# A change to a kernel

A Trainium2 kernel in raw Bass. Each change is traced through the code before it is run; then its result is given, and at the end why.

## The inputs

From the reference program:

~~~python
D_MODEL = 2048
BATCH = 1
SEQ = 256
DEPTH = 1
DEC_BATCH = 8
DEC_SEQ = 8
PAST_LEN = 1024
PAGE_SIZE = 128
HEAD_DIM = 64
RW_WIDTH = D_MODEL // 2
RW_HEADS = RW_WIDTH // HEAD_DIM
AT_WIDTH = D_MODEL - RW_WIDTH
AT_HEADS = AT_WIDTH // HEAD_DIM
MIX_WIDTH = RW_WIDTH + AT_WIDTH
DECAY_LORA = 64
ICLR_LORA = 64
GATE_LORA = 128
GN_EPS = 64e-5
IDX_HEADS = 16
IDX_DIM = 64
TOPK_MAX = 256
Q_BLOCK = 128
N_BUCKETS = 32
MAX_DISTANCE = 128
MEM_TOKENS = 256
X_HEADS = 4
X_HEAD_DIM = 128
X_WIDTH = X_HEADS * X_HEAD_DIM
N_GROUPS = 4
EXPERTS_PER_GROUP = 8
N_EXPERTS = N_GROUPS * EXPERTS_PER_GROUP
TOP_K_EXPERT = 2
D_EXPERT = 512
MOE_BLOCK = 64
NORM_EPS = 1e-6
RW_SPLITS = [RW_WIDTH, 2 * RW_WIDTH, 3 * RW_WIDTH, 3 * RW_WIDTH + DECAY_LORA, 3 * RW_WIDTH + DECAY_LORA + ICLR_LORA]
RW_PROJ = 3 * RW_WIDTH + DECAY_LORA + ICLR_LORA + GATE_LORA
AT_PROJ = 3 * AT_WIDTH + IDX_HEADS * IDX_DIM + IDX_DIM + IDX_HEADS
PROJ_WIDTH = RW_PROJ + AT_PROJ
~~~

The reference program's inputs, by name, type and shape:

~~~text
x_prompt: float32 [1, 256, 2048]
x_sample: float32 [8, 8, 2048]
mem_prompt: float32 [1, 256, 2048]
cache_k: float32 [1, 80, 128, 16, 64]
cache_v: float32 [1, 80, 128, 16, 64]
cache_idx_k: float32 [1, 80, 128, 64]
page_table: int32 [8, 8]
state_wkv: float32 [1, 8, 16, 64, 64]
state_shift: float32 [1, 8, 3328]
cache_mem_k: float32 [1, 8, 256, 4, 128]
cache_mem_v: float32 [1, 8, 256, 4, 128]
g_mix: float32 [1, 2048]
w_in: float32 [1, 2048, 7504]
mu_shift: float32 [1, 3328]
rw_w0: float32 [1, 1024]
rw_w2: float32 [1, 64, 1024]
rw_a0: float32 [1, 1024]
rw_a2: float32 [1, 64, 1024]
rw_g2: float32 [1, 128, 1024]
rw_kk: float32 [1, 1024]
rw_ka: float32 [1, 1024]
rw_rk: float32 [1, 16, 64]
rw_ln_g: float32 [1, 1024]
rw_ln_b: float32 [1, 1024]
w_out: float32 [1, 2048, 2048]
g_cross: float32 [1, 2048]
g_mem: float32 [1, 2048]
w_cq: float32 [1, 2048, 512]
w_ck: float32 [1, 2048, 512]
w_cv: float32 [1, 2048, 512]
w_co: float32 [1, 512, 2048]
g_ffn: float32 [1, 2048]
w_rg: float32 [1, 2048, 4]
b_rg: float32 [1, 4]
w_re: float32 [1, 2048, 32]
b_re: float32 [1, 32]
w_e1: float32 [1, 32, 2048, 512]
w_e3: float32 [1, 32, 2048, 512]
w_e2: float32 [1, 32, 512, 2048]
rel_bias: float32 [32, 16]
g_final: float32 [2048]
~~~

## The kernel

This version passes the check below. Parts that the changes do not touch are left out, as marked.

~~~python
import math
from contextlib import ExitStack
import numpy as np
import concourse.bass as bass
from concourse import mybir
F32 = mybir.dt.float32
I32 = mybir.dt.int32
ALU = mybir.AluOpType
ACT = mybir.ActivationFunctionType
AXX = mybir.AxisListType.X
P = 128
D = 2048
KT = D // P
SP_, SS = 256, 64
TOK = SP_ + SS
# ... lines 16 to 19 left out
HP = NH // 2
RWT = 26
# ... lines 22 to 26 left out
CH = 512
CP, CS = 16, 8
# ... lines 29 to 31 left out
XW, XH, MEM = 512, 4, 256
# ... lines 33 to 47 left out
def consts():
# ... lines 49 to 66 left out
    where, at, parts = {}, 0, []
    for n, a in cols:
        a = a.reshape(P, -1).astype(np.float32)
        where[n] = (at, a.shape[1])
        at += a.shape[1]
# ... lines 72 to 84 left out
    at, parts = 0, []
    for n, a in [("cn", cn), ("cns", pad(cns)), ("rep", pad(rep)), ("reph", reph), ("dqq", dqq), ("iota", p[:, None])]:
        a = a.reshape(P, -1).astype(np.float32)
        where[n] = (at, a.shape[1])
        at += a.shape[1]
        parts.append(a)
    out["c_dsa"] = np.ascontiguousarray(np.concatenate(parts, 1))
    at, parts = 0, []
    for n, a in [("ones", np.ones((P, P))), ("upto", p[:, None] <= p[None, :]), ("iota_slots", np.broadcast_to(np.arange(SLOTS), (P, SLOTS)))]:
        a = a.reshape(P, -1).astype(np.float32)
        where[n] = (at, a.shape[1])
        at += a.shape[1]
# ... lines 97 to 108 left out
def view(flat, at, *dims, rows=P):
    letters = "abcdef"[:len(dims)]
    z = flat[0:rows, at:at + math.prod(dims)]
    return z.rearrange(f"p ({' '.join(letters)}) -> p {' '.join(letters)}", **dict(zip(letters[1:], dims[1:]))) if len(dims) > 1 else z
def build(nc, I, O, C):
    st = ExitStack()
    with st:
        def keep(name, shape, dt=F32):
            return st.enter_context(nc.sbuf_tensor(name, shape, dt))
        sems = Semaphores(nc, st)
        sem, pool_dma_sem = sems.new, sems.of_pool_dma
        bank = [st.enter_context(nc.psum_tensor(f"bank{i}", [P, 512], F32)) for i in range(8)]
# ... lines 121 to 124 left out
        fr = keep("fr", [P, RWT, TOK])
        x1 = keep("x1", [P, 3, D])
        xf = x1[:, :, :].rearrange("p t d -> p (t d)")
        ph = (nc, pool_dma_sem, sem, bank, cm, cw, pcol, prm, fr)
        rev_d = nc.dram_tensor("rev_d", (NH, REV), F32, kind="Internal").ap()
        tp_d = nc.dram_tensor("tp_d", (NH, P, 3 * P), F32, kind="Internal").ap()
        bs_d = nc.dram_tensor("bs_d", (NH, T, KEYS), F32, kind="Internal").ap()
        ao_d = nc.dram_tensor("ao_d", (P, HP, TOK), F32, kind="Internal").ap()
        mkv_d = nc.dram_tensor("mkv_d", (2, P, 2, XW), F32, kind="Internal").ap()
        with ExitStack() as work_scope:
            work = work_scope.enter_context(nc.sbuf_tensor("work", [P, 16384], F32))
            wf = work[:, :]
# ... lines 137 to 143 stand in the diff
                     "pti": al("pti", [1, DB * NPG], I32), "nms": al("nms", [SS, KEYS]), "aos": al("aos", [P, HP, SS]), "ss": al("ss", [P, DB, RWT]), **A}
                S["ht"] = al("ht", [P, KT, TOK])
                wproj = al("w", [P, 2, KT, PCH])
                S.update(vtp=view(xf, 0, 2, AT), aop=view(xf, 2048, HP, SP_), ikw=view(xf, 5632, 3, 80), fa=view(wf, 0, ATT, TOK), ik2=view(wf, 10560, TOK),
                         iqs=view(wf, 10880, DB, HP, 2, T), wts=view(wf, 11904, 576), nm=view(wf, 12480, 2, SP_))
                S["ki"] = fr[:, 13:, :].rearrange("p n c -> p (n c)")[:, 0:DB * NPG * HD].rearrange("p (b n d) -> p b n d", b=DB, n=NPG)
                pj = Projection(sems, bank, wproj, S["ht"], S["fa"], fr, I["w_in"][0].rearrange("(kt p) n -> p kt n", p=P))
                project(ph, I, C, pj, rev_d, tp_d, bs_d, S)
                sems.clear()
                dsa_select(ph, I, O, pj, rev_d, tp_d, bs_d, S)
                sems.clear()
                dsa_prompt(ph, I, O, pj, tp_d, ao_d, S)
                sems.clear()
                sample_attention(ph, I, O, C, pj, bs_d, ao_d, S)
                sems.clear()
            with ExitStack() as tmp:
                al = lambda n, s, d=F32: tmp.enter_context(nc.sbuf_tensor(n, s, d))
                R = {"t": [al(f"t{i}", [P, HP, TOK])[:, :, :] for i in range(1, 7)] + [al("ar", [P, 2, HP, TOK])], **A}
# ... lines 162 to 170 stand in the diff
                S = {"mk": al("mk", [P, 2, XW]), "mv": al("mv", [P, 2, XW]), "mkt": al("mkt", [P, XH, MEM]), "qt": al("qt", [P, XH, TOK]),
                     "ckk": al("ckk", [P, 4, 2, XW]), **A}
                mix_out(ph, I, O, mkv_d, S)
                sems.clear()
                cross(ph, I, O, S)
                sems.clear()
        with ExitStack() as tmp:
            al = lambda n, s, d=F32: tmp.enter_context(nc.sbuf_tensor(n, s, d))
            S = {"x1": x1, "hn": al("hn", [P, 3, D]), "cmo": al("cmo", [P, CONSTS["c_moe"].shape[1]]), "c_moe": C["c_moe"],
                 "gates": al("gates", [P, 3, NE]), "slot": al("slot", [P, 3, NE]), "rounds": al("rounds", [P, 1], I32),
                 "gx": al("gx", [P, KT]), "w": al("wexp", [P, RING, 2, 4 * DE]), "s_w": [sems.lasting(f"wexp_in{i}") for i in range(RING)]}
            route(ph, I, S)
            sems.clear()
            experts(ph, I, S)
            sems.clear()
            finish(ph, I, O, S)
class Semaphores:
# ... lines 188 to 193 left out
    def lasting(self, name):
        return self.kept.enter_context(self.nc.semaphore(name))
# ... lines 196 to 212 left out
def norm_to_features(ph, tag, x, sizes, gain, ht, wait_x, tb, scratch, out=None, by_row=False):
    nc, pool_dma_sem, sem, bank, cm, cw, pcol, prm, fr = ph
# ... lines 215 to 235 left out
    def dve(v):
        for t, m in enumerate(sizes):
            v.wait_ge(ssq, t + 1)
            v.tensor_scalar(stats[:m, 1, t:t + 1], stats[:m, 0, t:t + 1], 1.0 / D, EPS, ALU.mult, ALU.add).then_inc(msq, 1)
# ... lines 240 to 242 left out
        for t, m in enumerate(sizes):
            for q in range(KT // 4):
                v.wait_ge(tpm, 4 * t + q + 1)
                v.tensor_tensor(ht[:, 4 * q:4 * q + 4, 128 * t:128 * t + m],
# ... lines 247 to 261 left out
PCH = 256
IQ0, K0, V0, Q0 = 1, 9, 17, 25
FILL_SELECT, FILL_PROMPT, FILL_PROMPT0 = KT * (ATT - K0), 112, 16
class Projection:
    def __init__(self, sems, bank, w, ht, fa, fr, win):
        self.bank, self.w, self.ht, self.win = bank, w, ht, win
        self.s_w = [sems.lasting("win0_in"), sems.lasting("win1_in")]
        self.made, self.taken = sems.lasting("f_made"), sems.lasting("f_taken")
# ... lines 270 to 281 left out
    def load(self, sp, upto):
        while self.sp_at < min(upto, len(self.cols)):
# ... lines 284 to 287 left out
            sp.dma_start(self.w[:, c % 2, :, 0:width], self.win[:, :, col:col + width]).then_inc(self.s_w[c % 2], 16)
            self.sp_at += 1
    def multiply(self, e, count):
        for _ in range(count):
# ... lines 292 to 294 left out
            if k == 0:
                e.wait_ge(self.s_w[c % 2], 16 * (c // 2 + 1))
# ... lines 297 to 310 left out
def project(ph, I, C, pj, rev_d, tp_d, bs_d, S):
    nc, pool_dma_sem, sem, bank, cm, cw, pcol, prm, fr = ph
    ht, ss, cd, pti, ki, ci = S["ht"], S["ss"], S["cd"], S["pti"], S["ki"], I["cache_idx_k"][0]
# ... lines 314 to 323 left out
    s_c, s_x, s_prin = sem("consts_in"), [sem(f"x_in{t}") for t in range(3)], (pool_dma_sem("params_in_pool"), sem("params_in_act"))
# ... lines 325 to 328 left out
    act_n, dve_n, pe_n, (tpr, nt) = norm_to_features(
        ph, "mix", x, [m for _, m in TILES], gain, ht, lambda e, t: e.wait_ge(s_x[t], 16), (6, 7), (junk, stats))
    def load_params(eng, names, s_):
        for name in names:
            r0, k = PRM[name]
            src = (I[name][0] if name != "rw_rk" else I[name][0].rearrange("h d -> (h d)")).rearrange("(r p) -> r p", p=P)
            eng.dma_start(prin[r0 % P:r0 % P + k, r0 // P, :], src).then_inc(s_, 16)
# ... lines 336 to 340 left out
    with nc.Block() as block:
        @block.sync
        def _(sp):
            for t, (t0, m) in enumerate(TILES):
                src = I["x_prompt"][0] if t < 2 else I["x_sample"].rearrange("b t d -> (b t) d")
                sp.dma_start(x[:m, t, :], src[t0 % SP_:t0 % SP_ + m, :]).then_inc(s_x[t], 16)
                if t == 0:
                    sp.dma_start(cm[:, :], C["c_main"]).then_inc(s_c, 16)
            src = I["state_shift"][0].rearrange("b (c p) -> (b c) p", p=P)
            for g in range(2):
                sp.dma_start(ssin[:, g, :], src[104 * g:104 * g + 104, :]).then_inc(s_ss, 16)
            params_in(sp)
            pj.load(sp, 2)
            sp.dma_start(bk, C["c_bkt"]).then_inc(s_bk, 16)
            sp.dma_start(rb[:, :], I["rel_bias"]).then_inc(s_bk, 16)
            sp.dma_start(cd[:, :], C["c_dsa"]).then_inc(s_cd, 16)
# ... lines 357 to 391 left out
        def _(e):
            e.wait_ge(s_c, 16)
# ... lines 394 to 416 left out
def load_recurrent_constants(sp, I, C, S):
    wf, s_lora = S["wf"], S["s_lora"]
    sp.dma_start(view(wf, LORA["w2a2"], NH * HD, rows=64), I["rw_w2"][0]).then_inc(s_lora, 16)
    sp.dma_start(wf[64:P, LORA["w2a2"]:LORA["w2a2"] + NH * HD], I["rw_a2"][0]).then_inc(s_lora, 16)
    sp.dma_start(view(wf, LORA["heads"], CONSTS["c_heads"].shape[1]), C["c_heads"]).then_inc(s_lora, 16)
    sp.dma_start(view(wf, MEMX, 2, D), I["mem_prompt"][0].rearrange("(t p) d -> p t d", p=P)).then_inc(S["s_memx"], 16)
    sp.dma_start(view(wf, LORA["g2"], NH * HD), I["rw_g2"][0]).then_inc(s_lora, 16)
def load_memory_weights(sp, I, S, c):
    dst = view((S["wf"], S["xf"])[c % 2], MEMW[c % 2], KT, PCH)
    src = I[("w_ck", "w_cv")[c // 2]][0].rearrange("(kt p) n -> p kt n", p=P)[:, :, PCH * (c % 2):PCH * (c % 2) + PCH]
    sp.dma_start(dst, src).then_inc(S["s_wm"][c % 2], 16)
def rwkv_prepare(ph, I, O, C, mkv_d, R):
    nc, pool_dma_sem, sem, bank, cm, cw, pcol, prm, fr = ph
    t1, t2, t3, t4, t5, t6, ar = R["t"]
    wf, s_lora, s_memx, s_wm = R["wf"], R["s_lora"], R["s_memx"], R["s_wm"]
# ... lines 432 to 443 left out
    ns_made, nr_root, nr_ready, nb_made, nb_read = [sem(n) for n in ("norm_sums", "norm_root", "norm_recip", "norm_spread", "norm_spread_read")]
# ... lines 445 to 451 left out
    with nc.Block() as block:
        @block.sync
        def _(sp):
# ... lines 455 to 458 left out
            for i, n in enumerate(("mk_p", "mv_p")):
                sp.wait_ge(mem_taken, 4 * i + 4)
                sp.dma_start(mkv_d[i], mkv[:, i, :, :]).then_inc(s_mkv, 16)
                for t in range(2):
                    sp.dma_start(O[n][0, 0].rearrange("s h d -> s (h d)")[P * t:P * t + P, :], mkv[:, i, t, :]).then_inc(s_mkv, 16)
            sp.wait_ge(s_mkv, 96)
        @block.vector
        def _(v):
# ... lines 467 to 473 left out
            for j in range(HP):
                v.wait_ge(nb_made, j + 1)
                v.tensor_tensor(t4[:, j, :], t4[:, j, :], bank[4 + j % 2][:, 0:TOK], ALU.mult).then_inc(nb_read, 1)
            v.wait_ge(mem_root, 2)
            v.reciprocal(rstd, root).then_inc(mem_rstd, 1)
            v.wait_ge(nb_read, HP)
# ... lines 480 to 506 left out
        def _(a):
            a.activation(fr[0:64, 24, :], fr[0:64, 24, :], ACT.Tanh).then_inc(squashed, 1)
            a.activation(fr[:, 25, :], fr[:, 25, :], ACT.Sigmoid).then_inc(squashed, 1)
# ... lines 510 to 533 left out
            for t in range(2):
                a.activation(root[:, t:t + 1], ssq[:, t:t + 1], ACT.Sqrt, scale=1.0 / D, bias=eps).then_inc(mem_root, 1)
# ... lines 536 to 548 left out
            for j in range(8):
                take(24 + j, fr[:, j, :], ACT.Copy)
# ... lines 551 to 553 left out
        def _(e):
            at = [0]
            def memory(count):
                for _ in range(count):
                    g, k = divmod(at[0], KT)
                    c, t = divmod(g, 2)
# ... lines 560 to 566 left out
                    at[0] += 1
# ... lines 568 to 578 left out
            for kind in ("decay", "iclr", "norm", "bonus", "gate"):
                if kind == "norm":
# ... lines 581 to 586 left out
                    for j in range(HP):
                        if j >= 2:
                            e.wait_ge(nb_read, j - 1)
                        e.matmul(bank[4 + j % 2][:, 0:TOK], hs.to_features(j), nr[:, :], start=True, stop=True).then_inc(nb_made, 1)
# ... lines 591 to 600 left out
                for j in range(8):
                    c = slice(j * P, (j + 1) * P)
                    lhs, rhs = {"decay": (w2a2[0:64, c], fr[0:64, 24, :]), "iclr": (w2a2[64:P, c], fr[64:P, 24, :]),
                                "bonus": (cw("bones"), t5[:, j, :]),
                                "gate": (g2[:, c], fr[:, 25, :])}[kind]
                    if n >= 4:
                        e.wait_ge(z_read, n - 3)
                    e.matmul(bank[n % 4][:, 0:TOK], lhs, rhs, start=True, stop=True).then_inc(z_made, 1)
# ... lines 609 to 615 stand in the diff
    kk, vv = fr[:, 8:16, :], fr[:, 16:24, :]
    with ExitStack() as tmp:
        al = lambda n, s, d=F32: tmp.enter_context(nc.sbuf_tensor(n, s, d))
        sta = al("sta", [P, 4, HD])
        ends = al("ends", [P, HP, 24])
    wf, xf = R["wf"], R["xf"]
    mts, nns, qys = view(wf, 0, 2, 4, 8, HD), view(wf, 4096, 2, 4, 8, HD), view(wf, 8192, 2, 2, 4, P)
    tm, ab, ak, a1 = view(wf, 10240, 2, 4, P), view(wf, 11264, 4, 2, P), view(wf, 12288, 4, 2, P), view(wf, 13312, 4, P)
    pw, xx = view(wf, 13824, 2, 2, 4, P), view(wf, 15872, 4, P)
    bx, vx, wx = view(xf, 0, 2, 8, P), view(xf, 2048, 2, 8, P), view(xf, 4096, 4, 8, HD)
    tms, bxs, vxs = view(wf, 10240, 4, 4, HD), view(xf, 0, 4, 8, HD), view(xf, 2048, 4, 8, HD)
# ... lines 627 to 632 left out
    tm_made, tm_read, ab_made, ab_read = sem("tm_made"), sem("tm_read"), sem("ab_made"), sem("ab_read")
    akv_made, x_begun, xm_made, x_added = sem("akv_made"), sem("x_begun"), sem("xm_made"), sem("x_added")
    sq_made, sq_read, bv_spread, w_spread = sem("sq_made"), sem("sq_read"), sem("bv_spread"), sem("w_spread")
    map_made, map_read, add_read, qy_read = sem("map_made"), sem("map_read"), sem("add_read"), sem("qy_read")
    qy_made, add_made = sem("qy_made"), sem("add_made")
# ... lines 638 to 648 left out
    GROUPS = [(hg, ti) for hg in range(2) for ti in (2, 0, 1)]
    NGR = len(GROUPS)
    EXPORTS = [(hg, b) for hg in range(2) for b in list(range(DB)) + [None]]
    def quads():
        k = 0
        for gi, (hg, ti) in enumerate(GROUPS):
            t0, m = TILES[ti]
            for q in range(1 if ti == 2 else 2):
                yield k, 2 * gi + q, gi, hg, ti, t0, m, q, 4 * hg + 2 * q
                k += 1
# ... lines 659 to 664 left out
    def parts(gi, place):
# ... lines 666 to 668 left out
        c, odd = divmod(place, 2)
# ... lines 670 to 680 left out
    with nc.Block() as block:
        @block.sync
        def _(sp):
            n = 0
            sp.wait_ge(ends_ready, 2)
            for hg in range(2):
                for b in range(DB):
                    if n >= 2:
# ... lines 689 to 694 stand in the diff
            def send(gi, places):
                for place in places:
                    for part, cg, c in parts(gi, place):
                        if part != "export":
                            continue
                        hg, b = EXPORTS[n[0]]
                        n[0] += 1
                        g.wait_ge(so_read, n[0])
                        dst = (O["wkv_p"][0, 0] if b is None else O["wkv_s"][0, b])[8 * hg:8 * hg + 8]
                        g.dma_start(dst.rearrange("h i j -> i h j"), so[:, (n[0] - 1) % 2, :, :].rearrange("i a (p j) -> i (a p) j", p=2)).then_inc(so_out[(n[0] - 1) % 2], 16)
            for k, f0, gi, hg, ti, t0, m, q, hp in quads():
# ... lines 706 to 722 left out
            send(NGR, range(16))
# ... lines 724 to 726 left out
        def _(a):
# ... lines 728 to 737 left out
            for k, f0, gi, hg, ti, t0, m, q, hp in quads():
                for p_ in range(2):
                    a.wait_ge(tm_made, 2 * k + p_ + 1)
                    if k:
                        a.wait_ge(qy_made, k)
# ... lines 743 to 762 left out
                for f in range(f0, f0 + (2 if ti == 2 else 1)):
# ... lines 764 to 766 left out
                    ins.then_inc(map_read, 1)
                for place in places(ti, q, 6) + places(ti, q, 7):
                    chain(gi, place)
            for place in range(16):
                chain(NGR, place)
        @block.vector
        def _(v):
# ... lines 774 to 778 left out
            def chain(gi, place):
                for part, cg, c in parts(gi, place):
                    hg, ti = GROUPS[cg]
                    t0, _ = TILES[ti]
                    C = CP if ti < 2 else CS
# ... lines 784 to 809 left out
                    v.tensor_tensor(yt[:, 4 * hg:4 * hg + 4, t0 + C * c:t0 + C * (c + 1)],
                                    bank[CHB][:, 0:4 * C].rearrange("p (a t) -> p a t", a=4),
                                    qys[:, buf, 1, :, C * c:C * (c + 1)], ALU.add).then_inc(y_read, 1)
                    n["ready"] += 1
                    v.wait_ge(st_ready, n["ready"])
            for k, f0, gi, hg, ti, t0, m, q, hp in quads():
                two = cw("ab16" if ti < 2 else "ab8").rearrange("s (a t) -> s a t", a=2)
                low = cw("lo16" if ti < 2 else "lo8")
                for i in range(2 if ti == 2 else 0):
                    v.wait_ge(ab_made, 6 * k + 2 * i + 2)
                    v.tensor_tensor((ab, ak)[i][:, :, :, 0:m], bank[2 + 2 * i][:, :].rearrange("s (h a t) -> s h a t", h=4, a=2),
                                    two.unsqueeze(1).to_broadcast([P, 4, 2, m]), ALU.mult).then_inc(ab_read, 2)
                if ti == 2:
                    v.wait_ge(ab_made, 6 * k + 6)
                    v.tensor_tensor(a1[:, :, 0:m], bank[6][:, 0:4 * m].rearrange("s (h t) -> s h t", h=4),
                                    low.unsqueeze(1).to_broadcast([P, 4, m]), ALU.mult).then_inc(ab_read, 2)
                for i in range(4 if ti < 2 else 0):
                    v.wait_ge(ab_made, 6 * k + i + 1)
# ... lines 828 to 831 left out
                for i in range(2 if ti < 2 else 0):
                    v.wait_ge(ab_made, 6 * k + 5 + i)
# ... lines 834 to 858 left out
                v.wait_ge(qy_made, k + 1)
# ... lines 860 to 870 left out
        def _(e):
            n = {"step": 0, "ready": 0, "load": 0, "export": 0}
            half = lambda z, h: z[HD * (h % 2):HD * (h % 2) + HD]
            def chain(gi, place):
                for part, cg, c in parts(gi, place):
                    hg, ti = GROUPS[cg]
                    C = CP if ti < 2 else CS
# ... lines 878 to 880 left out
                    if part == "step" and c == 0:
                        e.wait_ge(map_read, 2 * cg + 2)
# ... lines 883 to 910 left out
                    else:
                        src = stb if ti == 2 else sta
# ... lines 913 to 916 left out
            for k, f0, gi, hg, ti, t0, m, q, hp in quads():
# ... lines 918 to 930 left out
                if k:
                    e.wait_ge(map_read, f0)
                    e.wait_ge(add_read, f0)
                for i, src in enumerate((t4, kk)):
                    for h in range(4):
                        if ti < 2:
                            ins = e.matmul(bank[2 + 2 * i + h % 2][:, (h // 2) * 2 * m:(h // 2 + 1) * 2 * m], half(src[:, hp + h // 2, tok], h),
                                           half(ar[:, :, hp + h // 2, tok], h), start=True, stop=True)
                            if h >= 2:
                                ins.then_inc(ab_made, 1)
# ... lines 941 to 944 left out
                    if ti == 2:
                        ins.then_inc(ab_made, 2)
# ... lines 947 to 949 left out
                for h in range(4):
                    if ti < 2:
                        ins = e.matmul(bank[(6, 1)[h % 2]][:, (h // 2) * m:(h // 2 + 1) * m], half(ar[:, 0, hp + h // 2, tok], h),
                                       half(t4[:, hp + h // 2, tok], h), start=True, stop=True)
                        if h >= 2:
                            ins.then_inc(ab_made, 1)
# ... lines 956 to 959 left out
                if ti == 2:
                    ins.then_inc(ab_made, 2)
# ... lines 962 to 1012 left out
                else:
                    for b in range(2):
                        if b:
                            e.wait_ge(map_read, f0 + 1)
# ... lines 1017 to 1038 left out
                                out = half(bank[QYB][:, (2 * (i > 0) + h // 2) * m:(2 * (i > 0) + h // 2 + 1) * m], h)
                                ins = e.matmul(out, lhs, rhs[:, h, 1, 0:m], start=(i < 2), stop=(i != 1))
                            else:
                                out = bank[QYB][:, (4 * (i > 0) + h) * m:(4 * (i > 0) + h + 1) * m]
                                for r in (0, 1):
                                    ins = e.matmul(half(out, r), half(lhs, r), half(rhs[:, h, 1, 0:m], r), start=(i < 2), stop=(i != 1))
# ... lines 1045 to 1054 stand in the diff
        return e.matmul(out[:, :], fr[:, k, t0:t0 + m], w, start=start, stop=stop)
# ... lines 1056 to 1066 stand in the diff
    hs = HeadSums(heads)
    nr = R["al"]("gnroot", [NH, TOK])
    bc = lambda name: pcol(name)[:, 0:8].unsqueeze(2).to_broadcast([P, 8, TOK])
    with nc.Block() as block:
# ... lines 1071 to 1113 stand in the diff
                    e.wait_ge(nb_read, j - 2)
                e.matmul(bank[4 + j % 3][:, 0:TOK], hs.to_features(j), nr[:, :], start=True, stop=True).then_inc(nb_made, 1)
            attention_half(MIX_EARLY * (KT // 2) - at[0])
        @block.scalar
        def _(a):
            for n in range(8):
# ... lines 1120 to 1125 left out
        def _(v):
# ... lines 1127 to 1134 left out
            for j in range(8):
                v.wait_ge(nb_made, j + 1)
                v.tensor_tensor(t3[:, j, :], t3[:, j, :], bank[4 + j % 3][:, 0:TOK], ALU.mult).then_inc(nb_read, 1)
            v.wait_ge(nb_read, 8)
            d(v.tensor_tensor(t3, t3, bc("rw_ln_b"), ALU.add))
            d(v.tensor_tensor(t3, t3, t5, ALU.add))
            d(v.tensor_tensor(fr[:, 0:8, :], fr[:, 0:8, :], t3, ALU.mult))
def dsa_select(ph, I, O, pj, rev_d, tp_d, bs_d, S):
    nc, pool_dma_sem, sem, bank, cm, cw, pcol, prm, fr = ph
    fa, ik2, vtp, vts, ikw, nm, cd, iqs, wts, ki, nms = [S[n] for n in ("fa", "ik2", "vtp", "vts", "ikw", "nm", "cd", "iqs", "wts", "ki", "nms")]
    frf = fr[:, 0:13, :].rearrange("p n c -> p (n c)")
# ... lines 1146 to 1155 left out
    rl, acc, rln, wsc = view(S["xf"], 4096, 2, SP_), view(S["xf"], 4608, 2, SP_), view(S["xf"], 5120, DB, SS), view(S["xf"], 5872, 2, NH)
    sc, turns = view(S["wf"], 12992, KEYS, rows=SS), view(S["wf"], 14080, 2, KEYS)
# ... lines 1158 to 1171 left out
    with nc.Block() as block:
        @block.sync
        def _(sp):
# ... lines 1175 to 1177 left out
            for t, (t0, m) in enumerate(TILES):
                o_ = O["ik_p"][0, 0] if t < 2 else O["ik_s"][0].rearrange("b s d -> (b s) d")
# ... lines 1180 to 1186 left out
            for t, (t0, m) in enumerate(TILES):
                for i, n in enumerate("kv"):
                    sp.wait_ge(kt_read, 4 * t + 2 * i + 2)
                    o_ = (O[n + "_p"][0, 0].rearrange("s h d -> s (h d)") if t < 2 else O[n + "_s"][0].rearrange("b s h d -> (b s) (h d)"))
                    src = ktok[:m, t % 2, :] if n == "k" else vtp[:, t, :] if t < 2 else vts[:, :]
                    sp.dma_start(o_[t0 % SP_:t0 % SP_ + m, :], src).then_inc(s_kv[t], 16)
# ... lines 1193 to 1354 left out
def top_turn(v, d, r, sc, wk, m8, topk, nk, rows):
    src = sc if r == 0 else wk[:rows, (r - 1) % 2, 0:nk]
# ... lines 1357 to 1371 left out
def dsa_prompt(ph, I, O, pj, tp_d, ao_d, S):
    nc, pool_dma_sem, sem, bank, cm, cw, pcol, prm, fr = ph
# ... lines 1374 to 1394 left out
    with nc.Block() as block:
        @block.sync
        def _(sp):
            sp.wait_ge(S["s_rv"], 16 * (3 + DB))
            for n, (qt, hp) in enumerate(units):
# ... lines 1400 to 1402 left out
                src = tp_d[2 * hp:2 * hp + 2, :, P * (1 - qt):P * (1 - qt) + nk].rearrange("h p s -> p h s")
                sp.dma_start(bp[:, n % 2, :, 0:nk], src).then_inc(s_bp[n % 2], 16)
# ... lines 1405 to 1407 left out
            sp.dma_start(ao_d[:, :, 0:SP_], ao[:, :, :]).then_inc(S["s_aop"], 16)
# ... lines 1409 to 1484 left out
def sample_attention(ph, I, O, C, pj, bs_d, ao_d, S):
    nc, pool_dma_sem, sem, bank, cm, cw, pcol, prm, fr = ph
# ... lines 1487 to 1493 left out
    wf = S["wf"]
# ... lines 1495 to 1498 left out
    s_bs, s_ao, qs_zero = sem("sample_bias_in"), sem("attention_out"), sem("a_q_zero")
# ... lines 1500 to 1521 left out
    with nc.Block() as block:
        @block.sync
        def _(sp):
# ... lines 1525 to 1544 left out
            sp.dma_start(O["shift_p"][0, 0].rearrange("(c p) -> c p", p=P), shw[0:26, 0, :]).then_inc(s_sho, 16)
# ... lines 1546 to 1549 left out
            sp.dma_start(ao_d[:, :, SP_:], ao[:, :, :]).then_inc(s_ao, 16)
            sp.wait_ge(s_ao, 16)
# ... lines 1552 to 1681 left out
        def _(v):
# ... lines 1683 to 1692 left out
            def shift(g):
                c0, n = 2 * g, 2
                v.wait_ge(pj.taken, ATT + c0 + n)
                v.tensor_copy(sho[:, :, c0:c0 + n], fr[:, c0:c0 + n, SP_ - 1:TOK:8].rearrange("p c i -> p i c")).then_inc(sho_ready, 1)
                f, dd = fr[:, c0:c0 + n, :], diff[:, 0:n, :]
# ... lines 1698 to 1730 left out
def mix_out(ph, I, O, mkv_d, S):
    nc, pool_dma_sem, sem, bank, cm, cw, pcol, prm, fr = ph
    x1, mk, mv, mkt, qt_, ckk = S["x1"], S["mk"], S["mv"], S["mkt"], S["qt"], S["ckk"]
    with ExitStack() as tmp:
        al = lambda n, s, d=F32: tmp.enter_context(nc.sbuf_tensor(n, s, d))
        xn = al("xn", [P, 3, D])
        stats = al("stats2", [P, 10])
        ht = al("ht2", [P, KT, TOK])
        sh = al("sh", [SS, CH // 2])
    w = view(S["wf"], 0, 2, KT, CH)
    eps, ssq, root, rstd = stats[:, 0:1], stats[:, 1:4], stats[:, 4:7], stats[:, 7:10]
    s_mkv, s_w = sem("mkv_in"), [sem("wmix0_in"), sem("wmix1_in")]
    t_made, t_read, x_added = sem("mix_tiles"), sem("mix_read"), sem("x1_added")
    mt_made, mt_read, sh_done = sem("mk_turned"), sem("mk_taken"), sem("half_moved")
    n_eps, n_ssq, n_root, n_rstd, n_scaled, n_turned, n_kept = [sem("cross_" + n) for n in ("eps", "squares", "root", "recip", "scaled", "turned", "kept")]
    kt = lambda a: a.rearrange("(kt p) n -> p kt n", p=P)
    ckd = I["cache_mem_k"][0].rearrange("b (t p) h d -> b p t (h d)", p=P)
    with nc.Block() as block:
        @block.sync
        def _(sp):
            for i, dst in enumerate((mk, mv)):
# ... lines 1752 to 1764 stand in the diff
                a.wait_ge(mt_made, i + 1)
                a.activation(mkt[:, 2 * i:2 * i + 2, :], bank[4 + i][:, :].rearrange("p (h s) -> p h s", h=2), ACT.Copy).then_inc(mt_read, 1)
            a.wait_ge(n_eps, 1)
            for t, (t0, m) in enumerate(TILES):
                a.wait_ge(x_added, 10 + t)
                a.activation(xn[:m, t, :], x1[:m, t, :], ACT.Square, accum_out=ssq[:m, t:t + 1]).then_inc(n_ssq, 1)
                a.wait_ge(n_ssq, t + 1)
                a.activation(root[:m, t:t + 1], ssq[:m, t:t + 1], ACT.Sqrt, scale=1.0 / D, bias=eps[:m, :]).then_inc(n_root, 1)
                a.wait_ge(n_rstd, t + 1)
                a.activation(xn[:m, t, :], x1[:m, t, :], ACT.Copy, scale=rstd[:m, t:t + 1]).then_inc(n_scaled, 1)
            for j in range(XH):
# ... lines 1776 to 1778 left out
        def _(v):
            v.memset(eps, EPS).then_inc(n_eps, 1)
            v.wait_ge(S["s_x1"], 48)
            def keep(t):
                m = TILES[t][1]
                for q in range(KT // 4):
                    v.wait_ge(n_turned, 4 * t + q + 1)
                    v.tensor_tensor(ht[:, 4 * q:4 * q + 4, P * t:P * t + m], bank[4 + q % 3][:, 0:4 * m].rearrange("p (a m) -> p a m", a=4),
                                    pcol("g_cross")[:, 4 * q:4 * q + 4].unsqueeze(2).to_broadcast([P, 4, m]), ALU.mult).then_inc(n_kept, 1)
            for c in range(4):
                for t, (t0, m) in enumerate(TILES):
                    n = 3 * c + t
                    out = bank[MIX_BANK[n]]
                    v.wait_ge(t_made, n + 1)
                    if t == 2:
                        v.tensor_copy(sh[:, :], out[SS:2 * SS, 0:CH // 2]).then_inc(sh_done, 1)
                        xs = x1[:m, t, CH * c:CH * c + CH // 2]
                        v.tensor_tensor(xs, xs, out[:m, 0:CH // 2], ALU.add).then_inc(sh_done, 1)
                        v.wait_ge(sh_done, 2 * c + 2)
                        xs = x1[:m, t, CH * c + CH // 2:CH * c + CH]
                        v.tensor_tensor(xs, xs, sh[:, :], ALU.add).then_inc(x_added, 1)
                        v.wait_ge(x_added, n + 1)
                    else:
                        xs = x1[:m, t, CH * c:CH * c + CH]
# ... lines 1803 to 1811 left out
        def _(e):
# ... lines 1813 to 1825 left out
            for c in range(4):
                for t in range(3):
                    n = 3 * c + t
                    if n >= MIX_EARLY:
                        same = [i for i in range(n) if MIX_BANK[i] == MIX_BANK[n]]
                        e.wait_ge(x_added, same[-1] + 1)
                    if t == 0 and c >= 2:
                        e.wait_ge(s_w[c % 2], 16)
                    if t == 0 and c < 2:
# ... lines 1835 to 1841 stand in the diff
                        for i in range(2):
                            for h in (2 * i, 2 * i + 1):
                                for t_ in range(2):
                                    ins = e.transpose(bank[4 + i][:, (h % 2) * MEM + P * t_:(h % 2) * MEM + P * t_ + P], mk[:, t_, P * h:P * h + P], cw("ident"))
                            ins.then_inc(mt_made, 1)
            e.wait_ge(mt_read, 2)
            for t in range(3):
                turn(t)
            e.wait_ge(n_kept, 12)
            e.wait_ge(x_added, 12)
# ... lines 1852 to 1863 stand in the diff
        kts = al("kts", [P, 2, XH, MEM])
        qx = al("qx", [P, DB, XH * 40])
        lg = al("clg", [P, 4, 4, MEM])
        pt = al("cpt", [P, 2, 4, P])
        sm = al("csm", [P, 4, 3, 4])
    s_w, s_k, s_v = S["s_wco"], S["s_ck"], sem("cvv_in")
# ... lines 1870 to 1879 left out
    with nc.Block() as block:
# ... lines 1881 to 1886 left out
        def _(a):
            for b in range(4):
                a.dma_start(cvv[:, b, :, :], cvd[b]).then_inc(s_v, 16)
# ... lines 1890 to 1900 left out
            def take_out(n):
# ... lines 1902 to 1907 left out
                if u[0] == "p":
                    a.activation(ot[:, :, P * u[1]:P * u[1] + P], bank[6][:, :].rearrange("p (h q) -> p h q", h=XH), ACT.Copy).then_inc(o_read, 1)
                else:
                    g0 = SP_ + 32 * u[1]
                    a.activation(ot[:, :, g0:g0 + 32].rearrange("p h (b q) -> p b h q", q=T),
                                 bank[6][:, 0:P].rearrange("p (b h q) -> p b h q", b=4, h=XH), ACT.Copy).then_inc(o_read, 1)
                if n == 2:
                    for b in range(4, 8):
                        a.dma_start(cvv[:, b - 4, :, :], cvd[b]).then_inc(s_v, 16)
# ... lines 1917 to 1927 left out
        def _(e):
            def prompt_logits(n):
                tok = slice(P * n, P * n + P)
                for h in range(XH):
# ... lines 1932 to 1934 left out
            def sample_logits(n):
# ... lines 1936 to 1948 left out
                for b in range(4 * g, 4 * g + 4):
# ... lines 1950 to 1953 left out
                    for h in range(XH):
# ... lines 1955 to 1985 left out
            def x_out(t):
                t0, m = TILES[t]
                e.wait_ge(s_w, 16)
# ... lines 1989 to 2044 left out
def route(ph, I, S):
    nc, pool_dma_sem, sem, bank, cm, cw, pcol, prm, fr = ph
# ... lines 2047 to 2068 left out
    ht = flat[:, 0:KT * TOK].rearrange("p (k t) -> p k t", k=KT)
# ... lines 2070 to 2075 left out
    with nc.Block() as block:
        @block.sync
        def _(sp):
            sp.dma_start(gx[:, :], I["g_ffn"][0].rearrange("(p k) -> p k", p=P)).then_inc(s_gx, 16)
            sp.dma_start(cmo[:, :], S["c_moe"]).then_inc(s_in, 16)
            sp.dma_start(wr[:, :, 0:NG], I["w_rg"][0].rearrange("(p kt) n -> p kt n", p=P)).then_inc(s_in, 16)
            sp.dma_start(wr[:, :, NG:], I["w_re"][0].rearrange("(p kt) n -> p kt n", p=P)).then_inc(s_in, 16)
            sp.dma_start(x1[SS:P, 2, 0:D // 2], x1[0:SS, 2, D // 2:]).then_inc(s_half, 16)
# ... lines 2084 to 2160 left out
def load_expert_unit(sp, I, S, p, u, ahead=0):
    w, s_w = S["w"], S["s_w"]
    for a_ in range(2):
# ... lines 2164 to 2168 left out
        if u < 8:
            src = weights.rearrange("(g a) (p kt) n -> g p a kt n", a=2, p=P)
            src = src[0:1] if isinstance(p, int) else src[bass.DynSlice(p, 1)]
            src = src[:, :, a_, 4 * (u % 4):4 * (u % 4) + 4, :].squeeze(0)
            dst = w[:, u % RING, a_, :].rearrange("p (k n) -> p k n", k=4)
        else:
            src = weights.rearrange("(g a) (f p) n -> g p a f n", a=2, p=P)
            src = src[0:1] if isinstance(p, int) else src[bass.DynSlice(p, 1)]
            src = src[:, :, a_, u - 8, :].squeeze(0)
            dst = w[:, u % RING, a_, :]
        sp.dma_start(dst, src).then_inc(s_w[u % RING], 16)
def experts(ph, I, S):
    nc, pool_dma_sem, sem, bank, cm, cw, pcol, prm, fr = ph
    x1, hn, cmo, gates, slot, rounds = S["x1"], S["hn"], S["cmo"], S["gates"], S["slot"], S["rounds"]
    w, s_w = S["w"], S["s_w"]
# ... lines 2184 to 2204 left out
    with nc.Block() as block:
# ... lines 2206 to 2227 left out
        def quads(eng, rounds_, step):
            with eng.Fori(0, rounds_) as r:
                step(r, 0, 0, True, False)
                with eng.Fori(0, QUADS // 2 - 1) as i:
                    step(r, 2 * i + 1, 1, False, False)
                    step(r, 2 * i + 2, 0, False, False)
                step(r, QUADS - 1, 1, False, True)
# ... lines 2235 to 2281 left out
        def _(a):
# ... lines 2283 to 2285 left out
            def step(r, q, buf, first, last):
                for h in range(2):
# ... lines 2288 to 2295 left out
                    for c in range(4):
                        a.activation(ys[:, CH * c:CH * c + CH], bank[2 + c][:, :], ACT.Copy).then_inc(y_read, 1)
# ... lines 2298 to 2301 left out
        def _(e):
# ... lines 2303 to 2320 left out
            def hidden(g, buf, h, units):
                for u in units:
                    e.wait_ge(s_w[u % RING], 64 * g + 32 * (u // RING + 1))
# ... lines 2324 to 2342 left out
            def step(r, q, buf, first, last):
                for h in range(2):
# ... lines 2345 to 2370 left out
                    for f in range(4):
                        u = 8 + f
                        e.wait_ge(s_w[u % RING], 64 * g + 32 * (u // RING + 1))
# ... lines 2374 to 2386 left out
def finish(ph, I, O, S):
    nc, pool_dma_sem, sem, bank, cm, cw, pcol, prm, fr = ph
# ... lines 2389 to 2399 left out
    with nc.Block() as block:
        @block.sync
        def _(sp):
# ... lines 2403 to 2405 left out
            for t in range(2):
                sp.wait_ge(fo, t + 1)
                sp.dma_start(O["y_p"][0, P * t:P * t + P, :], x1[:, t, :]).then_inc(s_o, 16)
# ... lines 2409 to 2423 left out
        def _(v):
            for t in range(3):
# ... lines 2426 to 2432 left out
                v.tensor_scalar(st_[:, 1, t:t + 1], st_[:, 0, t:t + 1], 1.0 / D, EPS, ALU.mult, ALU.add).then_inc(ms, 1)
# ... lines 2434 to 2454 left out
    arrays, ins, cons, outs = {}, {}, {}, {}
# ... lines 2456 to 2458 left out
        ins[name] = nc.dram_tensor(f"in_{name}", a.shape, _mybir.dt.from_np(a.dtype), kind="ExternalInput").ap()
# ... lines 2460 to 2467 left out
~~~

## The check

Each version is built for the chip and then run in the instruction-level simulator with its race detector on. The run must end, and the outputs must be finite and agree with the reference within bounds. A version can fail by a data race, a semaphore race, a deadlock, NaN or inf, wrong values, a read of memory that it has not written, or a refusal by the build. The simulator fills memory that was never written with NaN and refuses most reads of bytes that still belong to an earlier tile.

## Change 1, to the kernel above

~~~diff
--- before.py
+++ after.py
@@ -137,7 +137,7 @@
             A = {"xf": xf, "wf": wf, "x1": x1, "s_rv": sems.lasting("bias_rows_out"), "s_aop": sems.lasting("prompt_attention_out"),
                  "s_lora": sems.lasting("lora_in"), "s_memx": sems.lasting("mem_in"), "s_wm": [sems.lasting(f"wmem{i}_in") for i in range(2)],
                  "s_wlow": [sems.lasting(f"wmix{i}_low_in") for i in range(2)], "s_whigh": [sems.lasting(f"wmix{i}_high_in") for i in range(2)],
-                 "s_x1": sems.lasting("x1_in"), "s_wco": sems.lasting("wco_in"), "s_ck": [sems.lasting(f"ckk_in{i}") for i in range(4)]}
+                 "s_x1": sems.lasting("x1_in"), "s_ao": sems.lasting("attention_in"), "s_wco": sems.lasting("wco_in"), "s_ck": [sems.lasting(f"ckk_in{i}") for i in range(4)]}
             with ExitStack() as tmp:
                 al = lambda n, s, d=F32: tmp.enter_context(nc.sbuf_tensor(n, s, d))
                 S = {"vts": al("vts", [SS, AT]), "cd": al("cd", [P, CONSTS["c_dsa"].shape[1]]), "qn": al("qn", [P, HP, SS]), "kn": al("kn", [P, HP, SS]),
@@ -162,9 +162,9 @@
                 R["al"] = al
                 rwkv_prepare(ph, I, O, C, mkv_d, R)
                 sems.clear()
-                rwkv_core(ph, I, O, R)
+                rwkv_core(ph, I, O, ao_d, R)
                 sems.clear()
-                rwkv_finish(ph, I, O, C, ao_d, R)
+                rwkv_finish(ph, I, O, C, R)
                 sems.clear()
             with ExitStack() as tmp:
                 al = lambda n, s, d=F32: tmp.enter_context(nc.sbuf_tensor(n, s, d))
@@ -609,7 +609,7 @@
                     n += 1
                     memory({"decay": 0, "iclr": 2, "bonus": 1, "gate": 1}[kind])
             memory(KT * 8 - at[0])
-def rwkv_core(ph, I, O, R):
+def rwkv_core(ph, I, O, ao_d, R):
     nc, pool_dma_sem, sem, bank, cm, cw, pcol, prm, fr = ph
     t1, t2, t3, t4, t5, t6, ar = R["t"]
     yt = t3
@@ -689,6 +689,11 @@
                         sp.wait_ge(si_turned, n - 1)
                     sp.dma_start(si[:, n % 2, :, :], I["state_wkv"][0, b, 8 * hg:8 * hg + 8].rearrange("h i j -> i h j")).then_inc(si_in[n % 2], 16)
                     n += 1
+            nq = len(list(quads()))
+            sp.wait_ge(ab_made, 6 * nq)
+            sp.dma_start(fr[:, 8:16, :], ao_d).then_inc(R["s_ao"], 16)
+            sp.wait_ge(qy_made, nq)
+            load_high_rows(sp, I, R, 0)
         @block.gpsimd
         def _(g):
             n = [0]
@@ -1045,10 +1050,28 @@
                 ins.then_inc(qy_made, 1)
                 for place in places(ti, q, 7):
                     chain(gi, place)
+            e.wait_ge(map_read, 2 * NGR)
             for place in range(16):
                 chain(NGR, place)
+                if place in (9, 11, 13):
+                    early_products(e, bank, fr, R, 2 * (place - 9), 4)
 MIX_EARLY = 5
+MIX_IN_CORE = 12
 MIX_BANK = [0, 1, 2, 3, 7, 1, 2, 3, 0, 1, 2, 3]
+def load_high_rows(sp, I, R, c):
+    src = I["w_out"][0].rearrange("(kt p) n -> p kt n", p=P)[:, KT // 2:, CH * c:CH * c + CH]
+    sp.dma_start(view(R["wf"], 0, 2, KT, CH)[:, 1 - c, KT // 2:, :], src).then_inc(R["s_whigh"][c], 16)
+def early_products(e, bank, fr, R, at, count):
+    w = view(R["wf"], 0, 2, KT, CH)
+    for i in range(at, at + count):
+        n, k = divmod(i, KT // 2)
+        k += KT // 2
+        c, t = divmod(n, 3)
+        if i == 0:
+            e.wait_ge(R["s_ao"], 16)
+        if k == KT // 2:
+            e.wait_ge(R["s_whigh"][c], 16)
+        mix_product(e, bank[MIX_BANK[n]], fr, w[:, 1 - c, k, :], k, t, k == KT // 2, False)
 def mix_product(e, out, fr, w, k, t, start, stop):
     t0, m = TILES[t]
     if t < 2:
@@ -1056,11 +1079,11 @@
     for a_ in range(2):
         ins = e.matmul(out[SS * a_:SS * a_ + SS, 0:CH // 2], fr[:, k, SP_:], w[:, CH // 2 * a_:CH // 2 * (a_ + 1)], start=start, stop=stop)
     return ins
-def rwkv_finish(ph, I, O, C, ao_d, R):
+def rwkv_finish(ph, I, O, C, R):
     nc, pool_dma_sem, sem, bank, cm, cw, pcol, prm, fr = ph
     t1, t2, t3, t4, t5, t6, ar = R["t"]
     s_made, s_read, sq, fch, fdone = sem("gn_sums"), sem("gn_read"), sem("gn_squares"), sem("gn_chain"), sem("gn_sqrt")
-    s_c, s_ao, nb_made, nb_read = sem("gn_consts_in"), sem("attention_in"), sem("gn_spread"), sem("gn_spread_read")
+    s_c, nb_made, nb_read = sem("gn_consts_in"), sem("gn_spread"), sem("gn_spread_read")
     epsb = R["al"]("gneps", [P, 1])
     heads = view(t6.rearrange("p a b -> p (a b)"), 0, CONSTS["c_heads"].shape[1])
     w = view(R["wf"], 0, 2, KT, CH)
@@ -1071,43 +1094,31 @@
         @block.sync
         def _(sp):
             sp.dma_start(heads[:, :], C["c_heads"]).then_inc(s_c, 16)
-            sp.dma_start(fr[:, 8:16, :], ao_d).then_inc(s_ao, 16)
-            for c in range(2):
-                src = I["w_out"][0].rearrange("(kt p) n -> p kt n", p=P)[:, :, CH * c:CH * c + CH]
-                sp.dma_start(w[:, c, KT // 2:, :], src[:, KT // 2:, :]).then_inc(R["s_whigh"][c], 16)
+            load_high_rows(sp, I, R, 1)
             for t, (t0, m) in enumerate(TILES):
                 src = I["x_prompt"][0] if t < 2 else I["x_sample"].rearrange("b t d -> (b t) d")
                 sp.dma_start(R["x1"][:m, t, :], src[t0 % SP_:t0 % SP_ + m, :]).then_inc(R["s_x1"], 16)
             for c in range(2):
                 src = I["w_out"][0].rearrange("(kt p) n -> p kt n", p=P)[:, :, CH * c:CH * c + CH]
-                sp.dma_start(w[:, c, 0:KT // 2, :], src[:, 0:KT // 2, :]).then_inc(R["s_wlow"][c], 16)
-            sp.wait_ge(s_ao, 16)
+                sp.dma_start(w[:, 1 - c, 0:KT // 2, :], src[:, 0:KT // 2, :]).then_inc(R["s_wlow"][c], 16)
         @block.tensor
         def _(e):
-            at = [0]
+            at = [MIX_IN_CORE]
             def attention_half(count):
-                for _ in range(count):
-                    n, k = divmod(at[0], KT // 2)
-                    k += KT // 2
-                    c, t = divmod(n, 3)
-                    if at[0] == 0:
-                        e.wait_ge(s_ao, 16)
-                    if k == KT // 2:
-                        e.wait_ge(R["s_whigh"][c], 16)
-                    mix_product(e, bank[MIX_BANK[n]], fr, w[:, c, k, :], k, t, k == KT // 2, False)
-                    at[0] += 1
+                early_products(e, bank, fr, R, at[0], count)
+                at[0] += count
             for j in range(8):
                 if j >= 3:
                     e.wait_ge(s_read, j - 2)
                 e.matmul(bank[4 + j % 3][:, 0:TOK], cw("bones"), t3[:, j, :], start=True, stop=True).then_inc(s_made, 1)
-            attention_half(14)
+            attention_half(8)
             e.wait_ge(s_read, 8)
             e.wait_ge(sq, 1)
             e.wait_ge(s_c, 16)
             for j in range(8):
                 ins = e.matmul(bank[4][0:NH, 0:TOK], hs.to_heads(j), t1[:, j, :], start=(j == 0), stop=(j == 7))
             ins.then_inc(s_made, 1)
-            attention_half(8)
+            attention_half(6)
             e.wait_ge(sq, 2)
             for j in range(8):
                 if j >= 3:
@@ -1752,13 +1763,13 @@
                 sp.dma_start(dst[:, :, :], mkv_d[i]).then_inc(s_mkv, 16)
             for c in (2, 3):
                 sp.wait_ge(t_made, 3 * c - 3)
-                sp.dma_start(w[:, c % 2, :, :], kt(I["w_out"][0])[:, :, CH * c:CH * c + CH]).then_inc(s_w[c % 2], 16)
+                sp.dma_start(w[:, 1 - c % 2, :, :], kt(I["w_out"][0])[:, :, CH * c:CH * c + CH]).then_inc(s_w[c % 2], 16)
             sp.wait_ge(t_made, 9)
-            sp.dma_start(w[:, 0, :, :], kt(I["w_cq"][0])).then_inc(s_w[0], 16)
+            sp.dma_start(w[:, 1, :, :], kt(I["w_cq"][0])).then_inc(s_w[0], 16)
             for b in range(4):
                 sp.dma_start(ckk[:, b, :, :], ckd[b]).then_inc(S["s_ck"][b], 16)
             sp.wait_ge(t_made, 12)
-            sp.dma_start(view(S["wf"], 8192, XH, D), I["w_co"][0].rearrange("(h p) n -> p h n", p=P)).then_inc(S["s_wco"], 16)
+            sp.dma_start(view(S["wf"], 0, XH, D), I["w_co"][0].rearrange("(h p) n -> p h n", p=P)).then_inc(S["s_wco"], 16)
         @block.scalar
         def _(a):
             for i in range(2):
@@ -1835,7 +1846,7 @@
                         e.wait_ge(S["s_wlow"][c], 16)
                     ks = range(KT // 2) if n < MIX_EARLY else range(KT)
                     for k in ks:
-                        ins = mix_product(e, bank[MIX_BANK[n]], fr, w[:, c % 2, k, :], k, t, n >= MIX_EARLY and k == 0, k == ks[-1])
+                        ins = mix_product(e, bank[MIX_BANK[n]], fr, w[:, 1 - c % 2, k, :], k, t, n >= MIX_EARLY and k == 0, k == ks[-1])
                     ins.then_inc(t_made, 1)
                     if n == 6:
                         e.wait_ge(s_mkv, 32)
@@ -1852,12 +1863,12 @@
             e.wait_ge(s_w[0], 32)
             for j in range(XH):
                 for k in range(KT):
-                    ins = e.matmul(bank[j][:, 0:TOK], w[:, 0, k, P * j:P * j + P], ht[:, k, :], start=(k == 0), stop=(k == KT - 1))
+                    ins = e.matmul(bank[j][:, 0:TOK], w[:, 1, k, P * j:P * j + P], ht[:, k, :], start=(k == 0), stop=(k == KT - 1))
                 ins.then_inc(t_made, 1)
 def cross(ph, I, O, S):
     nc, pool_dma_sem, sem, bank, cm, cw, pcol, prm, fr = ph
     x1, mk, mv, mkt, qt_, ckk = S["x1"], S["mk"], S["mv"], S["mkt"], S["qt"], S["ckk"]
-    cvv, wco = view(S["wf"], 0, 4, 2, XW), view(S["wf"], 8192, XH, D)
+    cvv, wco = view(S["wf"], 0, 4, 2, XW), view(S["wf"], 0, XH, D)
     with ExitStack() as tmp:
         al = lambda n, s, d=F32: tmp.enter_context(nc.sbuf_tensor(n, s, d))
         ot = al("ot", [P, XH, TOK])
~~~

### Trace

1. Hunks in order.
- A gains lasting semaphore "attention_in" under `s_ao`.
- rwkv_core takes ao_d; rwkv_finish drops it.
- Core's sync queue gains the ao_d load into fr[:, 8:16, :] and `load_high_rows(…, 0)` into wf.
- Core's tensor queue gains a map_read wait and 12 early products into banks 0 and 1.
- New helpers: load_high_rows and early_products, both indexing half `1 - c`.
- rwkv_finish loses its ao_d load and s_ao wait; its w halves swap; counts become 12 + 8 + 6 + rest.
- mix_out swaps w halves for c = 2, 3; w_cq goes to half 1; w_co goes to wf offset 0.
- mix_out's products read half `1 - c % 2`; w_cq is read from half 1.
- cross: wco is viewed at wf 0, cvv stays at wf 0.

2. Addresses in wf (16384 floats per partition). `view(wf, 0, 2, KT, CH)` has halves of 16*512 = 8192 floats. Half 0 is 0..8191, half 1 is 8192..16383. Rows KT//2 and up begin 4096 into a half. So the high rows of c = 0 lie at 12288..16383, and those of c = 1 at 4096..8191.

3. Does the ao_d load overwrite kk in core while it is still read? `kk = fr[:, 8:16, :]`, and `for i, src in enumerate((t4, kk))` feeds the ab matmuls. The wait is `sp.wait_ge(ab_made, 6 * nq)`. quads() yields 1 + 2 + 2 = 5 per hg, so nq = 10 and the target is 60. Increments per quad for ti < 2: h = 2, 3 over two sources gives 4, plus 2 from the bank (6, 1) group, 6 in all. For ti = 2: 2 + 2 + 2 = 6. The 60th increment follows the last quad's kk matmuls. The Trainium skill's TensorE page says matmuls complete in program order, so those reads are over. Whether another engine reads kk in the omitted lines cannot be seen. The printed reads are covered.

4. Does `load_high_rows(sp, I, R, 0)` hit live scratch? 12288..16383 covers ak (12288), a1 (13312), pw (13824) and xx (15872 to 16383). tm, ab and qys end at or below 12287. The load waits for `qy_made` = 10, raised by the last output matmul of the last quad, so PE's uses of that scratch in issue order precede it. The remaining chain reads mts, nns and qys below 10240. The tms area is 10240..11263, also outside. Nothing printed touches the range afterwards.

5. Can the new PE wait `map_read, 2 * NGR` hang? NGR = 6, target 12. Scalar raises map_read twice per f-pair group: ti = 2 gives two in one quad, ti < 2 gives one in each of two quads. The sum is 12, all raised inside the quads loop, before scalar's trailing chain. It is reachable without PE's tail.

6. Early products. place 9 gives at = 0, place 11 gives 4, place 13 gives 8, count 4 each, so i = 0..11. i = 0..7 is n = 0, bank 0, k = 8..15; i = 8..11 is n = 1, bank 1, k = 8..11. i = 0 waits `s_ao` 16; k = 8 waits s_whigh[0] 16. Both loads hang only on ab_made and qy_made, already past. Bank 1 last held the a1 product, as far as the print shows; vector reads it and PE's later work depends on that result. Bank 0's users and CHB are in omitted lines, so no claim is made. The groups stay open into rwkv_finish, which prints only bank 4 + j % 3 for its own sums, so no other `start=True` there clears bits in 0 or 1.

7. rwkv_finish: `at = [12]`, then 8 gives 20, 6 gives 26, and the last call is `MIX_EARLY * 8 - 26` = 14, reaching 40. n = 3 starts at i = 24 with c = 1 and waits s_whigh[1], loaded by `load_high_rows(sp, I, R, 1)` into 4096..8191, the old nns, after core has ended. Low rows go to `w[:, 1 - c, 0:KT // 2]`, matching. The removed sync `wait_ge(s_ao, 16)` has its replacement on PE in core, which orders the consumer.

8. mix_out halves. c = 0 reads half 1, c = 1 half 0, c = 2 half 1, c = 3 half 0. Loading c = 2 into half 1 waits t_made 3, which ends c = 0. c = 3 into half 0 waits 6, which ends c = 1. w_cq into half 1 waits 9, which ends c = 2. The s_w[0] count is 16 then 32, matching `e.wait_ge(s_w[0], 32)`. w_co into 0..8191 waits t_made 12, which ends c = 3. All in step.

9. The cross line: `cvv, wco = view(S["wf"], 0, 4, 2, XW), view(S["wf"], 0, XH, D)`. cvv spans 4*2*512 = 4096 floats, 0..4095. wco spans 4*2048 = 8192 floats, 0..8191. Are the two ever live together? wco is loaded at the end of mix_out on the sync queue with `then_inc(S["s_wco"], 16)`, and the printed waiter is PE in x_out, `e.wait_ge(s_w, 16)`. cvv is loaded first thing by the scalar queue in cross: `for b in range(4): a.dma_start(cvv[:, b, :, :], cvd[b]).then_inc(s_v, 16)`, with no wait in front. Batch b occupies 1024*b..1024*b+1023, so the four loads cover wco heads 0 and 1.

10. Could anything between the two loads order them? PE in mix_out still multiplies w_cq out of half 1 after w_co is issued, so time passes, but time is not order. w_co is raised on a lasting semaphore that `sems.clear()` between the phases is not meant to touch, and no printed scalar wait names s_wco. The Trainium skill's DMA page says two DMAs are ordered only through the first one's completion semaphore, being otherwise spread over 16 independent engines. So sync's write of w_co and scalar's write of cvv to 0..4095 are an unordered write pair. An end-of-block barrier of engines does not, as printed, wait for that DMA.

11. Does the pair also damage values? Whichever lands last owns 0..4095. If cvv wins, the x_out product reads memory V values as w_co rows for heads 0 and 1, and the output is wrong. The second batch, `for b in range(4, 8)` into `cvv[:, b - 4, …]` after n == 2, writes there again, while PE reads wco in x_out. The overlap therefore fails whatever the timing, and in the old layout, wco at 8192, the areas were disjoint.

12. Weighing. Core's early loads and products close on the printed waits, apart from omitted bank users. The certain fault is the cvv and wco overlap. With the race detector on, its first sign should be the unordered DMA writes at the start of cross, before any output is compared; wrong values would be the sign if that order were somehow accepted. The forecast is a data race.

Verdict before the run: it fails with a data race (chance of passing: 3 in 100).

### Result

The version failed with a data race.

~~~text
RaceCondition: Single-core race (core 0)
WRITE(work) without proper synchronization with prior op WRITE(work) that updates wco_in to 16, but this WRITE only waited on wco_in >= 0. Both are SDMA packets (numbered per (queue, engine) ring, over the whole run, in the order their producers registered them): prior is packets on HWDGE queue of SP (qSPDynamicHW) engines 0,1,2,3,4,5,6,7,8,9,10,11,12,13,14,15 (#261 on engine 0); current is packets on HWDGE queue of Activation (qActDynamicHW) engines 0,1,2,3,4,5,6,7,8,9,10,11,12,13,14,15 (#6 on engine 0): different DMA queues, and nothing but a waited semaphore orders packets across queues. Re [cut]
Prior Instruction I-12658 :  SP DMACopy wait:S[mix_tiles]>=12 out=[dt.float32@work_set:[[16384, 128], [2048, 4], [1, 2048]]] in=[dt.float32@in_w_co_set:[[2048, 128], [262144, 4], [1, 2048]]] queue=qSPDynamicHW mode=Copy oob_is_err=True cce_op=AluOpType.bypass single_packet=False ant_dge_precooked=True  update:S[wco_in]+=16
Current Instruction I-13183 : ACT DMACopy out=[dt.float32@work_set:[[16384, 128], [512, 2], [1, 512]]] in=[dt.float32@in_cache_mem_v_set:[[512, 128], [65536, 2], [1, 512]]] queue=qActDynamicHW mode=Copy oob_is_err=True cce_op=AluOpType.bypass single_packet=False ant_dge_precooked=True  update:S[cvv_in]+=16
~~~

## Trying a fix

Steps 9 to 11 found it. Prior I-12658 is SP's `w_co` load (`mix_tiles`>=12, `wco_in`+=16); current I-13183 is Activation's waitless `cvv` load (`cvv_in`+=16). Both write `work` from float 0. Moving `cvv` to 8192 restores disjointness, which a wait alone could not. The message is cut.

~~~diff
--- before.py
+++ after.py
@@ -1869,5 +1869,5 @@
     nc, pool_dma_sem, sem, bank, cm, cw, pcol, prm, fr = ph
     x1, mk, mv, mkt, qt_, ckk = S["x1"], S["mk"], S["mv"], S["mkt"], S["qt"], S["ckk"]
-    cvv, wco = view(S["wf"], 0, 4, 2, XW), view(S["wf"], 0, XH, D)
+    cvv, wco = view(S["wf"], 8192, 4, 2, XW), view(S["wf"], 0, XH, D)
     with ExitStack() as tmp:
         al = lambda n, s, d=F32: tmp.enter_context(nc.sbuf_tensor(n, s, d))
~~~

`wco` keeps floats 0 to 8191 and `cvv` takes 8192 to 12287, so both batches of `cvv` miss it. That range held `w_cq`, whose load PE awaited and whose reads belong to `mix_out`; the old layout reused half 0 the same way across that phase boundary. No count changes. The remaining risk is a left-out view of `wf` in `cross`, or wrong values from an early product that the race hid. Chance of passing: 91 in 100.

The patched version passed the check.

The run confirms that no reported fault remains once `cvv` and `wco` share no float; the patched version was not run on a chip. The patch cures the fault without added order and gives up no part of the change. "Both write `work` from float 0" goes past the message, which prints no offset: `w_co` starts there by its view, while batch 0 for Activation is likely. The forecast named left-out views of `wf` only as a risk.

## Why change 1 failed

The reported race turns on one rule, printed in the message and found on the Trainium skill's DMA page: only a waited completion semaphore orders DMAs of different queues. Before the change no such wait was needed, because `wco` sat at 8192 and `cvv` ended at 4095.

By code and DMA page a chip is harmed: either order destroys V rows or `w_co` rows (not run).

The trace in hindsight. Step 9 decided it, by laying out both views and finding no wait before the `cvv` loads; step 10 supplied the ordering rule.

Step 6 is false where it says "Both loads hang only on ab_made and qy_made": on the same sync queue they also sit behind `ends_ready` 2 and the `si_turned` waits, up to 14 for the 16 state loads. The patched version's pass shows no deadlock there in the simulator.

Step 6's "Bank 1 last held the a1 product" rested on omitted lines. That pass raises no objection to the new early products and loads of steps 3 to 8.

To carry over. When a change swaps the halves of a shared scratch buffer, recompute the float range of every view of it in the next phase, and check that two tensors live together stay disjoint; two loads by SP or Activation into the same bytes, on one queue or on two, need a waited semaphore between them, and even that does not help while both tensors are still needed.
